# A change to a kernel

A Trainium2 kernel in raw Bass. Each change is traced through the code before it is run; then its result is given, and at the end why.

## The inputs

From the reference program:

~~~python
D_MODEL = 1024
BATCH = 1
SEQ = 512
DEPTH = 2
HEAD_DIM = 64
N_HEADS = 16
DIL_WINDOWS = (128, 512, 2048)
DIL_RATES = (1, 4, 16)
N_DIL = 3
N_KV_HEADS = 2
CMP_STRIDE = 16
CMP_LEN = 32
CMP_HIDDEN = 128
SEL_BLOCK = 64
N_SELECT = 16
SLIDE_WINDOW = 512
D_FF = 2816
Q_BLOCK = 128
ROPE_THETA = 10000.0
EPS = 1e-6
DEPTH_2 = 1
D_MIX = D_MODEL
D_LRU = D_MIX // 2
D_CONV = D_MIX - D_LRU
LRU_HEADS = 8
LRU_HEAD_DIM = D_LRU // LRU_HEADS
LRU_CONV_WIDTH = 4
LRU_C = 8.0
LRU_A_MIN = 0.9
LRU_A_MAX = 0.999
CONV_GROUPS = 8
CONV_GROUP_DIM = D_CONV // CONV_GROUPS
CONF_KERNEL = 31
PEER_HEADS = 8
PEER_N_KEYS = 128
PEER_N_EXPERTS = PEER_N_KEYS ** 2
PEER_D_QUERY = 256
PEER_HALF = PEER_D_QUERY // 2
PEER_TOPK = 16
PEER_BLOCK = 128
_drawn_inputs = setup_inputs
def setup_inputs(seed=0):
    out = dict(first_inputs(seed))
    for name, value in second_inputs(seed + 1).items():
        if name != "x":
            out[name + "_2"] = value
    return out
def setup_inputs(seed=0):
    import zlib
    import numpy as np
    out = dict(_drawn_inputs(seed))
    spreads = {}
    factors = {'a_q_gain': 6.881,
     'a_k_gain': 7.149,
     'kv_norm_g': 4.644,
     'kv_k_gain': 8.0,
     'b_q_gain': 8.0,
     'lru_b_rg_2': 36.591,
     'lru_b_ig_2': 7.661,
     'conf_norm_g_2': 13.964,
     'conf_norm_b_2': 15.289,
     'beta_lru_2': 17.473,
     'beta_conv_2': 18.682,
     'ffn_norm_g_2': 15.642,
     'final_norm_g_2': 8.694,
     'mix_norm_g_2': 2.744}
    for name, (base, spread) in spreads.items():
        noise = np.random.default_rng([zlib.crc32(name.encode()), seed]).standard_normal(out[name].shape)
        drawn = base * np.exp(spread * noise) if base else spread * noise
        out[name] = __import__('jax').numpy.asarray(drawn.astype(out[name].dtype))
    for name, factor in factors.items():
        out[name] = (out[name] * factor).astype(out[name].dtype)
    return out
~~~

## The kernel

This version passes the check below. Parts that the changes do not touch are left out, as marked.

~~~python
import concourse.bass as bass
import numpy as np
from concourse import mybir
from contextlib import ExitStack
F32 = mybir.dt.float32
F32R = mybir.dt.float32r
BF16 = mybir.dt.bfloat16
U32 = mybir.dt.uint32
ALU = mybir.AluOpType
ACT = mybir.ActivationFunctionType
AX = mybir.AxisListType
P = 128
T = 512
D = 1024
# ... lines 15 to 46 left out
def two_step(eng, count, body, start=0):
    pairs = count // 2
    if pairs > 1:
        with eng.Fori(0, pairs) as i:
            body(i, start)
            body(i, start + 1)
    else:
        for c in range(start, start + 2 * pairs):
            body(0, c)
    if count % 2:
        body(0, start + count - 1)
def load_slab(k, sp, i, c):
    if isinstance(i, int) and i * 2 + c >= N_SLABS:
        return
    sp.wait_ge(k.raw_free, 2 * i + c + 1)
    sp.dma_start(k.raw[:, c % 2, :], k.w_dram[bass.ds(2 * i + c, 1), :, :].rearrange("a p n -> (a p) n"),
                 ).then_inc(k.raw_in[c % 2], 16)
# ... lines 64 to 93 left out
class Ada:
# ... lines 95 to 113 left out
    def credit(self, ve):
        ve.sem_inc(self.s["used"], self.ring)
    def add(self, i, m):
        k, ve = self.k, self.k.nc.vector
# ... lines 118 to 122 left out
        k, ve = self.k, self.k.nc.vector
        ve.wait_ge(self.s["used"], 16 * i + 8 * half + 8 + self.ring)
        at = bass.ds(16 * i + 8 * (half + self.base), KT)
# ... lines 126 to 129 left out
        k, ve = self.k, self.k.nc.vector
# ... lines 131 to 145 left out
def stage_init(k, d):
    nc = k.nc
    with ExitStack() as ctx:
# ... lines 149 to 153 left out
        def _(sp):
# ... lines 155 to 157 left out
            load_slab(k, sp, 0, 0)
            load_slab(k, sp, 0, 1)
            sp.wait_ge(const, 32)
            sp.sem_inc(k.n["h"], KT)
        @blk.gpsimd
        def _(gp):
            ada.load_c(gp, d)
            for m in range(2 * KT):
                ada.load(gp, d, 0, m)
# ... lines 167 to 175 left out
        def _(pe):
            pe.sem_inc(k.slab_used, 2)
# ... lines 178 to 181 left out
        def _(ve):
            ve.sem_inc(k.raw_free, 2)
# ... lines 184 to 217 left out
    V = k.nc.vector
# ... lines 219 to 228 left out
def norm_high(k, act, stage, shift, between=None):
    for t in range(KT):
        act.wait_ge(k.n["scaled"], KT * k.heads + t + 1)
        k.nc.scalar.activation(k.xh[:, t, :], stage[:, t % 2, :], ACT.Identity,
                               bias=0.0 if shift is None else shift[:, t:t + 1]).then_inc(k.n["hi"], 1)
        if t == 2 and between:
            between()
def norm_low(k, ve, stage, gain, shift, rb, permuted=False, between=None):
    V = k.nc.vector
# ... lines 238 to 248 left out
    for t in range(KT):
# ... lines 250 to 252 left out
        V.scalar_tensor_tensor(k.xl[:, t, :], stage[:, t % 2, :], 0.0 if shift is None else shift[:, t:t + 1],
# ... lines 254 to 258 left out
def stage_ffn(k, name, norm, gate, d=None, ada_base=None):
# ... lines 260 to 264 left out
    with ExitStack() as ctx:
# ... lines 266 to 269 left out
        if ada_base is not None:
# ... lines 271 to 274 left out
        def up_steps(eng, body):
            with eng.Fori(0, 3) as i:
# ... lines 277 to 281 left out
        def _(sp):
            two_step(sp, n_in + n_out, lambda i, c: load_slab(k, sp, i, c), f + 2)
        if ada:
            @blk.gpsimd
            def _(gp):
                ada.load_c(gp, d)
                with gp.Fori(0, 3) as i:
                    for m in range(2 * KT):
                        ada.load(gp, d, i, m)
        @blk.scalar
        def _(act):
# ... lines 293 to 304 left out
            two_step(act, n_out - 1, lambda i, c: split_hi(k, i, c), f + n_in + 2)
# ... lines 306 to 310 left out
        def _(ve):
            ve.sem_inc(prod_ready, 2)
            ve.sem_inc(hid_lo, 2)
            if ada:
                ada.credit(ve)
            def up(i, c, it):
                making = ada is not None and it is not None
# ... lines 318 to 335 left out
            two_step(ve, n_out - 1, lambda i, c: split_lo(k, i, c), f + n_in + 2)
# ... lines 337 to 347 left out
        def _(pe):
            def up(i, c, it, first=False):
                slab_ready(k, i, f + c)
                pe.wait_ge(prod_ready, 2 * i + c + 1)
                for kt, half in ([(kt, half) for kt in range(KT) for half in range(2)] if first else
                                 [(kt, half) for half in range(2) for kt in range(KT)]):
                        if first:
# ... lines 355 to 361 left out
            with pe.Fori(0, 2) as i:
# ... lines 363 to 366 left out
            def down(i, c, first=False, last_one=False):
                slab_ready(k, i, f + n_in + c)
                for n, m in enumerate((4, 5, 6, 7, 0, 1, 2, 3) if first else LAST if last_one else range(KT)):
                    if first and m == 4:
                        pe.wait_ge(hid_lo, 4)
                    if first and m == 5 and ada:
                        pe.wait_ge(ada.s["read"], 6)
                    if first and m == 0:
                        pe.wait_ge(hid_lo, FT + 2)
                    for r in range(2):
                        t = bass.ds(4 * i + 2 * c + r, 1)
                        last = mm3(k, bank(k, m), (f + n_in + c) % 2, r * D + m * P,
                                   hh[:, t, :].rearrange("p a t -> p (a t)"), hl[:, t, :].rearrange("p a t -> p (a t)"),
                                   first and r == 0, last_one and r == 1)
# ... lines 381 to 389 left out
            down(0, 0, first=True)
            two_step(pe, n_out - 2, down, 1)
# ... lines 392 to 404 left out
def stage_project_dilated(k, d, hf, norm, qkT, vt, mask):
    nc = k.nc
    f = FIRST["qkv"] + 18 * hf
    with ExitStack() as ctx:
# ... lines 409 to 424 left out
        def _(sp):
# ... lines 426 to 430 left out
            two_step(sp, 18, lambda i, c: load_slab(k, sp, i, c), f + 2)
# ... lines 432 to 434 left out
        def _(pe):
            pe.sem_inc(s["tr"], 4)
            def group(g, first=False):
                for c in range(3):
                    for part in range(2):
                        slab_ready(k, 3 * g, f + 2 * c + part)
                        for r in range(NB):
                            if part == 0:
                                pe.wait_ge(s["freed"], 12 * g + 4 * c + r + 1)
                            for q in range(4):
                                kt = 4 * part + q
                                if first and c == 0 and r == 0:
# ... lines 447 to 462 left out
            if hf == 0:
                norm_spread(k, pe, SUM_BANK)
                group(0, True)
                with pe.Fori(0, 2) as g:
                    group(g + 1)
            else:
                with pe.Fori(0, 3) as g:
                    group(g)
        @blk.scalar
        def _(act):
            act.sem_inc(s["trc"], 4)
            if hf == 0:
                norm_high(k, act, rot, norm[1])
            with act.Fori(0, 3) as g:
# ... lines 477 to 491 left out
        def _(ve):
            V = nc.vector
            ve.sem_inc(s["freed"], 4)
# ... lines 495 to 497 left out
            with ve.Fori(0, 3) as g:
# ... lines 499 to 533 left out
def stage_attend_dilated(k, d, hf, qkT, vt, mask):
    nc = k.nc
    with ExitStack() as ctx:
# ... lines 537 to 552 left out
        def _(gp):
            nc.gpsimd.memset(qs[HD:P, 0], 0.0).then_inc(s["zero"], 1)
            nc.gpsimd.memset(qs[0:HD, 1], 0.0).then_inc(s["zero"], 1)
            gp.sem_inc(s["staged"], 2)
            with gp.Fori(1, 4) as hp:
                for h2 in range(2):
                    gp.wait_ge(s["scores"], 8 * hp + 4 * (h2 + 1))
# ... lines 560 to 562 left out
        def _(pe):
            pe.sem_inc(s["scores"], 8)
            pe.sem_inc(s["tr"], 4)
            pe.sem_inc(s["pv"], 2)
# ... lines 567 to 569 left out
            with pe.Fori(0, 4) as hp:
# ... lines 571 to 608 left out
        def _(act):
            act.sem_inc(s["ptc"], 2)
            rows, src = queries(1, 0)
            nc.scalar.activation(qs[rows, 1, :, :], src, ACT.Copy).then_inc(s["first1"], 1)
            with act.Fori(0, 4) as hp:
# ... lines 614 to 630 left out
        def _(ve):
            V = nc.vector
            ve.sem_inc(s["masked"], 2)
            ve.sem_inc(s["o"], 4)
            rows, src = queries(0, 0)
            V.tensor_copy(qs[rows, 0, :, :], src).then_inc(s["first0"], 1)
            with ve.Fori(0, 4) as hp:
                def masked(v):
# ... lines 639 to 641 left out
                    ve.sem_inc(s["turn"], 1)
# ... lines 643 to 665 left out
def stage_out_projection(k, name, gate, permuted=False, attention=True):
    nc = k.nc
    f = FIRST[name]
    with ExitStack() as ctx:
# ... lines 670 to 675 left out
        def _(sp):
# ... lines 677 to 679 left out
            for c in range(4):
                load_slab(k, sp, 0, f + 2 + c)
# ... lines 682 to 715 left out
        def _(ve):
# ... lines 717 to 720 left out
            for c in range(4):
                split_lo(k, 0, f + 1 + c)
                for half in range(2):
# ... lines 724 to 730 left out
                    if gate is None:
# ... lines 732 to 747 left out
def stage_shared_kv(k, d, mod):
# ... lines 749 to 751 left out
    with ExitStack() as ctx:
# ... lines 753 to 771 left out
        def _(sp):
# ... lines 773 to 775 left out
            for c in range(3):
                load_slab(k, sp, 0, f + 2 + c)
# ... lines 778 to 920 left out
def stage_project_nsa(k, d, norm, qT, gates, kT, vn, kcT, vc):
    nc = k.nc
    f = FIRST["wq"]
    with ExitStack() as ctx:
# ... lines 925 to 935 left out
        def _(sp):
            for dst, src in ((rope[:], d["rope_nat"]), (gains[:], d["gains"][:, 6:7, :]), (wg[:], d["w_gate"])):
                sp.dma_start(dst, src).then_inc(s["const"], 16)
            for c in range(4):
                load_slab(k, sp, 0, f + 2 + c)
# ... lines 941 to 1044 left out
def stage_attend_nsa(k, d, qT, gates, kT, vn, kcT, vc):
    nc = k.nc
    NC, U = 31, 4 * NB * 3
    with ExitStack() as ctx:
# ... lines 1049 to 1073 left out
        def _(gp):
            with gp.Fori(0, 4) as jp:
                for hd in range(4):
                    gp.wait_ge(s["scores"], U * jp + 12 * (hd + 1))
# ... lines 1078 to 1081 left out
                    gp.wait_ge(s["qhi"], 4 * jp + hd + 1)
                    gp.sem_inc(s["gturn"], 1)
# ... lines 1084 to 1086 left out
        def _(pe):
            pe.sem_inc(s["scores"], U)
            pe.sem_inc(s["tr"], 3)
            pe.sem_inc(s["pv"], 6)
            pe.wait_ge(s["klo"], 1)
            with pe.Fori(0, 4) as jp:
# ... lines 1093 to 1132 left out
        def _(act):
            act.sem_inc(s["ptc"], 3)
# ... lines 1135 to 1140 left out
            with act.Fori(0, 4) as jp:
# ... lines 1142 to 1162 left out
        def _(ve):
            V = nc.vector
            ve.sem_inc(s["masked"], 3)
# ... lines 1166 to 1174 left out
            ve.sem_inc(s["o"], 2)
            ve.wait_ge(s["const"], 32)
            with ve.Fori(0, 4) as jp:
                def masked(u):
# ... lines 1179 to 1181 left out
                    ve.sem_inc(s["turn"], 1)
# ... lines 1183 to 1228 left out
def conv_tap(k, glu, acc, n):
    V = k.nc.vector
    tap, t = divmod(n, BY_VE)
    if tap == 0:
        return V.tensor_scalar(acc[:, t, :], glu[:, t, 0:T], col(k, "cconv_w", t), col(k, "cconv_b", t), ALU.mult, ALU.add)
    return V.scalar_tensor_tensor(acc[:, t, :], glu[:, t, tap:tap + T], col(k, "cconv_w", 4 * tap + t),
                                  acc[:, t, :], ALU.mult, ALU.add)
def stage_mixer_in(k, d, norm, z, glu, acc):
    nc = k.nc
    f = FIRST["win"]
    with ExitStack() as ctx:
# ... lines 1240 to 1243 left out
        def _(sp):
            two_step(sp, 8, lambda i, c: load_slab(k, sp, i, c), f + 2)
        @blk.tensor
        def _(pe):
            def step(i, c, first=False):
                slab_ready(k, i, f + c)
                pe.wait_ge(s["read"], 2 * i + c + 1)
                for kt, half in ([(kt, half) for kt in range(KT) for half in range(2)] if first else
                                 [(kt, half) for half in range(2) for kt in range(KT)]):
                    if first:
# ... lines 1254 to 1260 left out
            two_step(pe, 6, step, 2)
        @blk.scalar
        def _(act):
# ... lines 1264 to 1270 left out
            act.sem_inc(s["read"], 2)
# ... lines 1272 to 1279 left out
        def _(ve):
# ... lines 1281 to 1292 left out
            for j, upto in enumerate(EARLY):
                if j > 0:
                    split_lo(k, 0, f + 5 + j)
                while n < upto:
                    if n >= BY_VE:
                        ve.wait_ge(s["tap"], n - BY_VE + 1)
                    conv_tap(k, glu, acc, n).then_inc(s["tap"], 1)
                    n += 1
    k.heads += 1
def stage_mixer(k, d, norm):
    nc = k.nc
    with ExitStack() as ctx:
        z = scratch(k, ctx, "mx_z", [P, 16, T])
        y = scratch(k, ctx, "mx_y", [P, 8, T])
        with ExitStack() as conv:
            glu = scratch(k, conv, "cv_glu", [P, 4, T + 2 * MARGIN])
            acc = scratch(k, conv, "cv_acc", [P, 4, T])
            stage_mixer_in(k, d, norm, z, glu, acc)
            stage_conv_branch(k, d, glu, acc, y)
# ... lines 1312 to 1314 left out
def stage_conv_branch(k, d, glu, acc, y):
    nc = k.nc
    with ExitStack() as ctx:
# ... lines 1318 to 1326 left out
        def _(act):
# ... lines 1328 to 1333 left out
            nc.scalar.activation(acc[:, 3, :], bank(k, 7), ACT.Identity, bias=col(k, "cconv_b", 3)).then_inc(s["acc3"], 1)
            for t in range(4):
                act.wait_ge(s["cen"], t + 1)
                nc.scalar.activation(sq[:, t, :], acc[:, t, :], ACT.Square).then_inc(s["sq"], 1)
# ... lines 1338 to 1340 left out
            for t in range(4):
                act.wait_ge(s["n"], t + 1)
                nc.scalar.activation(y[:, 4 + t, :], acc[:, t, :], ACT.Silu, scale=col(k, "cn_g", t),
                                     bias=col(k, "cn_b", t)).then_inc(s["y"], 1)
        @blk.tensor
        def _(pe):
# ... lines 1347 to 1351 left out
            for t in range(4):
# ... lines 1353 to 1356 left out
                nc.tensor.matmul(bank(k, t), gones[:], acc[:, t, :], start=True, stop=True).then_inc(s["mean"], 1)
# ... lines 1358 to 1361 left out
        def _(ve):
            V = nc.vector
            for n in range(EARLY[-1], BY_VE * TAPS):
# ... lines 1365 to 1367 left out
                conv_tap(k, glu, acc, n).then_inc(s["tap"], 1)
            for t in range(4):
                ve.wait_ge(s["mean"], t + 1)
                V.scalar_tensor_tensor(acc[:, t, :], bank(k, t), -1.0 / HD, acc[:, t, :], ALU.mult, ALU.add)\
# ... lines 1372 to 1375 left out
            for t in range(4):
# ... lines 1377 to 1379 left out
                V.tensor_tensor(acc[:, t, :], acc[:, t, :], sq[:, t, :], ALU.mult).then_inc(s["n"], 1)
def stage_lru_branch(k, d, z, y):
    nc = k.nc
    with ExitStack() as ctx:
# ... lines 1384 to 1430 left out
        def _(ve):
# ... lines 1432 to 1450 left out
            e, q, q2, acc, m = (ls[:, j, :] for j in (1, 2, 3, 4, 5))
# ... lines 1452 to 1455 left out
            step(V.tensor_scalar(acc, q2, 1.0 / 17, 1.0 / 15, ALU.mult, ALU.add))
            for c in (13, 11, 9, 7, 5, 3, 1):
                step(V.tensor_tensor(acc, acc, q2, ALU.mult))
                step(V.tensor_scalar(acc, acc, 1.0 / c, None, ALU.add))
            step(V.tensor_tensor(acc, acc, q, ALU.mult))
            step(V.tensor_scalar(m, col(k, "lam", 0, 8), 0.0, 8.0, ALU.min, ALU.mult))
            step(V.scalar_tensor_tensor(m, acc, -16.0, m, ALU.mult, ALU.add))
# ... lines 1463 to 1492 left out
def stage_two_norms(k, d, y):
# ... lines 1494 to 1496 left out
    with ExitStack() as ctx:
# ... lines 1498 to 1500 left out
        s = signals(k, ctx, "tn_", ("sq", "pool_sq", "sum", "all", "mean", "std", "r8", "rinv", "scaled", "hi"))
# ... lines 1502 to 1512 left out
        def _(gp):
# ... lines 1514 to 1516 left out
        def _(pe):
            pe.wait_ge(s["sum"], len(ADDS))
# ... lines 1519 to 1528 left out
        def _(ve):
            V = nc.vector
            for n, (first, t) in enumerate(ADDS):
                half = first // 4
                if t in BY_POOL:
                    ve.wait_ge(s["pool_sq"], BY_POOL.index(t) + 1)
                else:
                    ve.wait_ge(s["sq"], (2, 4, 5, 6)[n])
                if n < 2:
                    V.scalar_tensor_tensor(sums[:, half, :], sq[:, first, :], EPS * T / P, sq[:, t, :], ALU.add, ALU.add)\
                        .then_inc(s["sum"], 1)
                else:
                    ve.wait_ge(s["sum"], n - 1)
                    V.tensor_tensor(sums[:, half, :], sums[:, half, :], sq[:, t, :], ALU.add).then_inc(s["sum"], 1)
            ve.wait_ge(s["all"], 1)
            V.tensor_scalar(r8[:, 0, :], k.ps[:, 0:2 * NB], 1.0 / T, None, ALU.mult).then_inc(s["mean"], 1)
            ve.wait_ge(s["std"], 1)
            V.reciprocal(r8[:, 1, :], r8[:, 0, :]).then_inc(s["r8"], 1)
            ve.wait_ge(s["rinv"], 1)
            def low(t):
                ve.wait_ge(s["hi"], t + 1)
                V.tensor_tensor(k.xl[:, t, :], sq[:, t, :], k.xh[:, t, :].bitcast(F32), ALU.subtract)
            for t in range(KT):
                g = col(k, "beta_l", t) if t < 4 else col(k, "beta_c", t - 4)
                V.scalar_tensor_tensor(sq[:, t, :], y[:, t, :], g, bank(k, 1 + t // 4), ALU.mult, ALU.mult)\
                    .then_inc(s["scaled"], 1)
                if t > 1:
                    low(t - 2)
            low(KT - 2)
            low(KT - 1)
HEADS, TOPK = 8, 16
STEPS = 20
N_U = 64
AT_V = 8 + N_U
PLAIN = (14, 15, 16)
SPREAD_AT = 17
LAST_AT = SPREAD_AT + 40
TAIL_AT = LAST_AT + 4
# ... lines 1567 to 1583 stand in the diff
        made += [pq[c + 1], u[2 * c], u[2 * c + 1]]
    return made + list(u[14:])
def stage_peer(k, d, norm, out):
    nc = k.nc
    f = FIRST["peer"]
    NG = TD // 32
    with ExitStack() as ctx:
        def into(stack):
            return lambda name, shape, dt=F32: scratch(k, stack, name, shape, dt)
        sb = into(ctx)
        sel = sb("peer_sel", [P, NB, 3, P])
        ge_flat = sb("px_act", [P, 4 * TD])
        ge = ge_flat[:].rearrange("p (j c t) -> p j c t", j=2, c=2)
        norm_ring = ge_flat[:, 0:2 * T].rearrange("p (j t) -> p j t", j=2)
        rows, x_tok = sb("ph_rows", [P, ROWS, D]), sb("ph_x", [P, D])
        names, dots, wts = sb("ph_names", [P, P], U32), sb("ph_dots", [P, P]), sb("ph_w", [P, P])
        acc = bank(k, 6, D)
        h_tok = sb("px_h", [P, NB, D])
        fin = sb("px_fin", [P, 3, P])[:, :, 0:NB]
        iota = sb("pr_iota", [P, P])
        with ExitStack() as part:
            sb = into(part)
            keys = sb("pr_keys", [P, 16, P])
            qt = sb("pr_qt", [P, 2, 2, T])
            sc, sc2 = sb("pr_s", [P, 2, 2, NB, P]), sb("pr_s2", [P, 2, NB, P])
            v, ix, ixf = sb("pr_v", [P, NB, 2, 16]), sb("pr_ix", [P, NB, 2, 16], U32), sb("pr_ixf", [P, NB, 2, 16], BF16)
            cand, cand2 = sb("pr_c", [P, NB, 16, 16]), sb("pr_c2", [P, NB, 16, 16])
            top, pos = sb("pr_top", [P, NB, 16]), sb("pr_pos", [P, NB, 16], U32)
            part_u, part_f = sb("pr_pu", [P, 2, NB, 16], U32), sb("pr_pf", [P, 2, NB, 16], BF16)
            diff, ex, den = sb("pr_diff", [P, NB, 16]), sb("pr_ex", [P, NB, 16]), sb("pr_den", [P, 2, NB])
            eq, pr = sb("pr_eq", [P, NB, 16, 16], BF16), sb("pr_pr", [P, NB, 16, 16], BF16)
            iota16 = sb("pr_iota16", [P, 16], BF16)
        with ExitStack() as part:
            sb = into(part)
            g = sb("ps_g", [P, 2, P, 32])
            st = sb("ps_t", [P, 3, TD])
            a, b = sb("ps_a", [P, 4, 4, P]), sb("ps_b", [P, 4, 4, P])
            minus_i, minus_g, dist = sb("ps_mi", [P, TD]), sb("ps_mg", [P, TD]), sb("ps_dist", [P, P])
        with ExitStack() as part:
            sb = into(part)
            ai = sb("px_ai", [P, 2, 2, TD])
            gt = sb("px_g", [P, 2, NG, 4, 32])
            pd = sb("px_pd", [P, 2, TD])
            gh, gl = sb("px_gh", [P, 2, 2, TD], F32R), sb("px_gl", [P, 2, 2, TD], F32R)
            sq, ot, gain = sb("px_sq", [P, D]), sb("px_o", [P, 2, D]), sb("px_gain", [P, D])
        s = signals(k, ctx, "px_", (
            "const", "i16", "qc", "smm", "sc", "ch", "sub", "ex", "u", "ug", "chained", "tr", "st", "ab", "dist", "act_a", "mm",
            "g", "ht", "htc", "prod", "hi", "lo", "y", "sum", "sq", "mean", "std", "rinv", "o", "out0", "out1",
            "act_out", "act_free", "g_out", "g_free", "names", "row_used", "ht3", "htc3", "x_tok", "acc", "gelu", "w", "gain"))
        row_in = list(signals(k, ctx, "px_", [f"row{j}" for j in range(ROWS)]).values())
        a_in = list(signals(k, ctx, "px_", [f"ain{j}" for j in range(2)]).values())
        g_in = list(signals(k, ctx, "px_", [f"gin{j}" for j in range(2)]).values())
        blk = ctx.enter_context(nc.Block(no_gpsimd_drain=True))
        def spread_steps(eng, body, last):
            with eng.Fori(0, 5) as i:
                for n in range(8):
                    body(i, n)
            for n in range(4):
                last(n)
        def value_steps(eng, body, between=None):
            for c in range(1, 5):
                body(0, c)
            if between:
                between()
            with eng.Fori(0, 14) as i:
                for c in range(1, 5):
                    body(i + 1, c)
# ... lines 1651 to 1662 stand in the diff
                sp.wait_ge(s["o"], n + 1)
                sp.dma_start(out[r * P:(r + 1) * P, :], ot[:, n % 2, :]).then_inc(s[f"out{n % 2}"], 16)
            for j in range(2):
                sp.wait_ge(s[f"out{j}"], 16 * (NB // 2))
# ... lines 1667 to 1685 stand in the diff
            def load_gates(m):
                if m >= 2:
                    gp.wait_ge(s["prod"], 4 * m - 4)
                gp.dma_start(gt[:, m % 2].rearrange("p g i t -> p g (i t)"),
                             k.g_dram[:, :, 128 * m:128 * m + 128].rearrange("g p n -> p g n")).then_inc(g_in[m % 2], 16)
            def gather(count):
                for n in range(asked[0], min(asked[0] + count, N_OPS)):
                    if n >= ROWS:
                        gp.wait_ge(s["row_used"], n - ROWS + 1)
# ... lines 1695 to 1732 stand in the diff
                    load_act(j + 3)
                if j % 2 == 0 and j // 2 + 2 < N_U // 2:
                    load_gates(j // 2 + 2)
                gather(value_ops(j))
            assert asked[0] == N_OPS
        def query(pe, i, c, n):
            slab_ready(k, i, n)
            first = isinstance(i, int)
            for kt, half in ([(kt, half) for kt in range(KT) for half in range(2)] if first else
                             [(kt, half) for half in range(2) for kt in range(KT)]):
                if first:
                    norm_tile(k, pe, kt)
                last = mm3(k, bank(k, 6 + half), n % 2, kt * 256 + half * P, k.xh[:, kt, :], k.xl[:, kt, :],
                           kt == 0, kt == KT - 1)
            last.then_inc(k.slab_used, 1)
        def scores(pe, i, c):
            pe.wait_ge(s["qc"], 2 * i + c + 1)
            if not (isinstance(i, int) and 2 * i + c < 1):
                pe.wait_ge(s["sc"], 2 * i + c)
            for half in range(2):
                for r in range(NB):
                    last = nc.tensor.matmul(bank(k, 4 + half, P, r * P), qt[:, c % 2, half, r * P:(r + 1) * P],
                                            keys[:, bass.ds(4 * i + 2 * c + half, 1), :].rearrange("p a n -> p (a n)"),
                                            start=True, stop=True)
            last.then_inc(s["smm"], 1)
        def keys_of(pe, h, j, i, n, between=None):
            slab_ready(k, i, n)
            for half in range(2):
                pe.wait_ge(s["ug"], 4 * h + 2 * j + half + 1)
                for kt in range(KT):
                    last = mm3(k, bank(k, 2 * (j % 2) + half, TD), n % 2, kt * 256 + half * P, k.xh[:, kt, 0:TD],
                               k.xl[:, kt, 0:TD], kt == 0, kt == KT - 1)
                last.then_inc(k.slab_used if half else s["u"], 1)
                if between:
                    between(half)
        def gate_tokens(pe, i, q):
            pe.wait_ge(s["ab"], 16 * i + q + 1)
            pe.wait_ge(s["act_a"], 16 * i + q + 2)
# ... lines 1771 to 1775 left out
        def values(pe, h, j, first=False, final=False):
            pe.wait_ge(s["lo"], 4 * h + 2 * j + 2)
            slab_ready(k, h, f + AT_V + j)
            slot = (f + AT_V + j) % 2
            for r in ((2, 0, 1) if first else range(NBD)):
                if first and r < 2:
                    pe.wait_ge(s["ug"], 2 * (N_U - 2 + r) + 2 + 4)
                tok = slice(r * P, (r + 1) * P)
                for dh in range(2):
                    for half in range(2):
                        at = half * D + dh * T
                        hi, lo = gh[:, j % 2, half, tok], gl[:, j % 2, half, tok]
                        for n, (x, w) in enumerate(((hi, k.whi), (hi, k.wlo), (lo, k.whi))):
                            last = nc.tensor.matmul(bank(k, 2 * r + dh), x, w[:, slot, at:at + T],
                                                    start=first and half == 0 and n == 0,
# ... lines 1791 to 1796 left out
        def _(pe):
            pe.sem_inc(s["ug"], 4)
            pe.sem_inc(s["mm"], 4)
# ... lines 1800 to 1808 left out
            two_step(pe, 7, head)
            for j in PLAIN:
                keys_of(pe, 0, j, 0, f + 8 + j)
                if j == PLAIN[0]:
                    pe.wait_ge(s["qc"], HEADS)
                    for q in range(KT):
                        last = nc.tensor.transpose(bank(k, 6, P, q * P), k.h[:, q, NBD * P:NB * P], k.ident[:])
# ... lines 1816 to 1818 left out
            for j in range(3):
                for r in range(NBD):
                    last = nc.tensor.transpose(bank(k, 4 + j, P, r * P), sel[:, r, j, :], k.ident[:])
                last.then_inc(s["tr"], 1)
            def step(i, n):
                keys_of(pe, 4 * i, SPREAD_AT + n, 4 * i, f + 8 + SPREAD_AT + n, lambda half: gate_tokens(pe, i, 2 * n + half))
            def last_step(n):
# ... lines 1826 to 1828 left out
                keys_of(pe, 0, LAST_AT + n, 0, f + 8 + LAST_AT + n, between)
            spread_steps(pe, step, last_step)
            for half in range(2):
                keys_of(pe, 0, TAIL_AT + half, 0, f + 8 + TAIL_AT + half)
                for r in range(NBD):
                    if half == 0:
                        pe.wait_ge(s["g"], 4 * (TD // 16) + 4)
                    else:
                        pe.wait_ge(s["htc"], r + 1)
# ... lines 1838 to 1840 left out
            two_step(pe, N_U - TAIL_AT - 2, lambda i, c: keys_of(pe, i, c, i, f + 8 + c), TAIL_AT + 2)
            pe.wait_ge(s["htc"], 2 * NBD)
            values(pe, 0, 0, first=True)
            value_steps(pe, lambda i, c: values(pe, 2 * i, c))
            values(pe, 0, 63, final=True)
        @blk.scalar
        def _(act):
# ... lines 1848 to 1858 left out
            def gelu(h, j, i, n, half):
                if half == 0:
                    act.wait_ge(s["u"], 2 * h + j + 1)
                    act.wait_ge(s["act_free"], 2 * h + j + 1)
                else:
                    act.wait_ge(k.slab_used, 2 * i + n + 3)
                A(ge[:, j % 2, half, :], bank(k, 2 * (j % 2) + half, TD), ACT.Gelu_apprx_tanh).then_inc(s["ug"], 1)
# ... lines 1866 to 1876 left out
            def gates_out(i, q):
                act.wait_ge(s["mm"], 16 * i + q + 5)
                if q % 8 == 0:
                    act.wait_ge(s["g_free"], 2 * i + q // 8 + 1)
                dst = g[:, q // 8, :, 4 * (q % 8):4 * (q % 8) + 4].rearrange("p i t -> p t i")
                A(dst, bank(k, 4 + q % 4).rearrange("p (t i) -> p t i", t=4), ACT.Copy).then_inc(s["g"], 1)
            def his(h, j):
                for half in range(2):
                    act.wait_ge(s["prod"], 4 * h + 2 * j + half + 1)
                    if half == 0 and not (isinstance(h, int) and 2 * h + j < 2):
                        act.wait_ge(k.slab_used, 2 * h + f + AT_V + j + 1)
# ... lines 1888 to 1890 left out
            act.sem_inc(s["g"], 4)
# ... lines 1892 to 1902 left out
            two_step(act, 7, head)
            for j in PLAIN:
                split_hi(k, 0, f + 8 + j + 1)
                if j == PLAIN[1]:
                    act.wait_ge(s["ht3"], 1)
                    A(h_tok[:, NBD, :], bank(k, 6, D), ACT.Copy).then_inc(s["htc3"], 1)
# ... lines 1909 to 1913 left out
            A(minus_g[:], bank(k, 6, TD), ACT.Copy, scale=-1.0).then_inc(s["st"], 1)
            A(minus_i[:], bank(k, 4, TD), ACT.Copy, scale=-1.0).then_inc(s["st"], 1)
            act.wait_ge(s["st"], 5)
            act.sem_inc(s["act_a"], 1)
            for q in range(2):
                distance(0, q)
                own_token(0, q)
            def gates_of(i, q, ahead=True):
                if ahead:
                    distance(i, q + 2)
                gates_out(i, q)
                if ahead:
                    own_token(i, q + 2)
            def step(i, n):
                at = 4 * i, SPREAD_AT + n, 4 * i, f + 8 + SPREAD_AT + n
                split_hi(k, 4 * i, f + 8 + SPREAD_AT + n + 1)
                for half in range(2):
                    gelu(*at, half)
                    gates_of(i, 2 * n + half)
            def last_step(n):
                split_hi(k, 0, f + 8 + LAST_AT + n + 1)
                for half in range(2):
                    gelu(0, LAST_AT + n, 0, f + 8 + LAST_AT + n, half)
                    for q in range(4 * n + 2 * half, 4 * n + 2 * half + 2):
                        gates_of(5, q, q < 14)
            spread_steps(act, step, last_step)
            def tail(h, j):
                split_hi(k, h, f + 8 + j + 1)
                gelus(h, j, h, f + 8 + j)
            for half in range(2):
                tail(0, TAIL_AT + half)
                for r in range(NBD):
                    act.wait_ge(s["ht"], NBD * half + r + 1)
                    A(h_tok[:, r, T * half:T * half + T], bank(k, 4 + r), ACT.Copy).then_inc(s["htc"], 1)
            two_step(act, N_U - TAIL_AT - 3, tail, TAIL_AT + 2)
            split_hi(k, 0, f + AT_V)
            his(0, 0)
            gelus(0, 63, 0, f + 8 + 63)
# ... lines 1952 to 1963 stand in the diff
                act.wait_ge(s["mean"], n + 1)
                A(fin[:, 1, r:r + 1], fin[:, 1, r:r + 1], ACT.Sqrt).then_inc(s["std"], 1)
        @blk.vector
        def _(ve):
            V = nc.vector
            made = [0]
            def link(i, c, ins):
                made[0] += 1
                ins.then_inc(s["ch"], 1)
                ve.wait_ge(s["ch"], STEPS * (2 * i + c + 2) + made[0])
            tiles = [(r, h) for r in range(NB) for h in range(2)]
            def best_of_each(i, c):
                made[0] = 0
                ve.wait_ge(s["sc"], 2 * i + c + 1)
                V.tensor_copy(den[:, 0, 0:1], iota[:, 0:1])
                for r, h in tiles:
                    ins = V.max(v[:, r, h, 0:8], sc[:, c % 2, h, r, :])
                link(i, c, ins)
                V.tensor_copy(den[:, 0, 1:2], iota[:, 0:1])
                for r, h in tiles:
                    V.max_index(ix[:, r, h, 0:8], v[:, r, h, 0:8], sc[:, c % 2, h, r, :])
                    ins = V.match_replace(sc2[:, h, r, :], v[:, r, h, 0:8], sc[:, c % 2, h, r, :], -3e38)
                link(i, c, ins)
                V.tensor_copy(den[:, 0, 2:3], iota[:, 0:1])
                for r, h in tiles:
                    ins = V.max(v[:, r, h, 8:16], sc2[:, h, r, :])
                link(i, c, ins)
                V.tensor_copy(den[:, 0, 3:4], iota[:, 0:1])
                for r, h in tiles:
                    ins = V.max_index(ix[:, r, h, 8:16], v[:, r, h, 8:16], sc2[:, h, r, :])
                link(i, c, ins)
            def best_of_pairs(i, c):
                made[0] = 4
                V.tensor_copy(ixf[:], ix[:])
                link(i, c, V.tensor_tensor(cand[:], v[:, :, 0, :].unsqueeze(3).to_broadcast([P, NB, 16, 16]),
                                           v[:, :, 1, :].unsqueeze(2).to_broadcast([P, NB, 16, 16]), ALU.add))
                V.tensor_copy(den[:, 1, 0:1], iota[:, 0:1])
                flat = lambda x, r: x[:, r].rearrange("p a b -> p (a b)")
# ... lines 2002 to 2019 left out
            def names_and_gates(i, c):
# ... lines 2021 to 2032 left out
                V.scalar_tensor_tensor(names[:, at], sel[:, NBD, 0, at], float(P), sel[:, NBD, 1, at], ALU.mult, ALU.add)\
# ... lines 2034 to 2039 left out
                assert made[0] == STEPS
            def one_hots(i, q, at_i):
                if at_i is not None:
# ... lines 2043 to 2058 left out
            def row_ready(turns, i, n):
                ve.wait_ge(row_in[n % ROWS], 16 * (turns * i + n // ROWS + 1))
            def dot(turns, i, n):
                row_ready(turns, i, n)
                row = rows[:, n % ROWS, :]
                V.scalar_tensor_tensor(row, row, 1.0, x_tok[:], ALU.mult, ALU.mult,
                                       accum_out=dots[:, bass.ds(turns * ROWS * i + n, 1)]).then_inc(s["row_used"], 1)
            def add_row(turns, i, n):
                row_ready(turns, i, n)
                ve.wait_ge(s["row_used"], turns * ROWS * i + n)
                V.scalar_tensor_tensor(acc, rows[:, n % ROWS, :], wts[:, bass.ds(turns * ROWS * i + n - P, 1)], acc,
                                       ALU.mult, ALU.add).then_inc(s["row_used"], 1)
            def weigh(at, n, count):
                ve.wait_ge(s["gelu"], count)
                V.tensor_tensor(wts[:, at:at + n], wts[:, at:at + n], sel[:, NBD, 2, at:at + n], ALU.mult).then_inc(s["w"], 1)
            def lows(h, j):
                for half in range(2):
                    V.wait_ge(s["hi"], 4 * h + 2 * j + half + 1)
                    V.tensor_tensor(gl[:, j % 2, half, :], pd[:, half, :], gh[:, j % 2, half, :].bitcast(F32),
                                    ALU.subtract).then_inc(s["lo"], 1)
            ve.sem_inc(s["ch"], 2 * STEPS)
            norm_low(k, ve, norm_ring, norm[0], norm[1], 5, between=lambda: split_lo(k, 0, f + 1))
            ve.wait_ge(s["const"], 48)
            V.tensor_copy(iota16[:], iota[:, 0:16]).then_inc(s["i16"], 1)
            ve.wait_ge(s["i16"], 1)
            best_of_each(0, 0)
            def head(i, c):
                n = f + 1 + 3 * c
                split_lo(k, 3 * i, n + 1)
                best_of_pairs(i, c)
                split_lo(k, 3 * i, n + 2)
                names_and_gates(i, c)
                split_lo(k, 3 * i, n + 3)
                best_of_each(i, c + 1)
            two_step(ve, 7, head)
            split_lo(k, 0, f + 8 + PLAIN[0] + 1)
            best_of_pairs(0, 7)
            split_lo(k, 0, f + 8 + PLAIN[1] + 1)
            names_and_gates(0, 7)
            ve.sem_inc(s["chained"], 1)
            split_lo(k, 0, f + 8 + PLAIN[2] + 1)
            ve.wait_ge(s["htc3"], 1)
            V.scalar_tensor_tensor(x_tok[:], h_tok[:, NBD, :], k.r4[:, 1, NBD:NB], x_tok[:], ALU.mult, ALU.mult)\
                .then_inc(s["x_tok"], 1)
            ve.wait_ge(s["st"], 3)
            for q in range(4):
# ... lines 2105 to 2130 stand in the diff
                split_lo(k, 2 * i, f + AT_V + c + 1)
                if (c + 1) % 2 == 0:
                    V.wait_ge(g_in[((c + 1) // 2) % 2], 16 * i + 16 * ((c + 1) // 4) + 16)
                products(2 * i, c + 1)
# ... lines 2135 to 2160 stand in the diff
            assert at == N_OPS
            def add(n):
                r = ORDER[n]
                if r == NBD:
                    ve.wait_ge(s["row_used"], N_OPS)
                    V.tensor_tensor(h_tok[:, r, :], h_tok[:, r, :], acc, ALU.add).then_inc(s["sum"], 1)
                    return
                ve.wait_ge(s["y"], r + 1)
                V.tensor_tensor(h_tok[:, r, :], h_tok[:, r, :], k.ps[:, 2 * r * T:2 * (r + 1) * T], ALU.add).then_inc(s["sum"], 1)
            def finish(n):
                r = ORDER[n]
                ve.wait_ge(s["sq"], n + 1)
                V.tensor_scalar(fin[:, 1, r:r + 1], fin[:, 0, r:r + 1], 1.0 / D, EPS, ALU.mult, ALU.add).then_inc(s["mean"], 1)
                ve.wait_ge(s["std"], n + 1)
                V.reciprocal(fin[:, 2, r:r + 1], fin[:, 1, r:r + 1]).then_inc(s["rinv"], 1)
                ve.wait_ge(s["rinv"], n + 1)
                if n >= 2:
                    ve.wait_ge(s[f"out{n % 2}"], 16)
                V.scalar_tensor_tensor(ot[:, n % 2, :], h_tok[:, r, :], fin[:, 2, r:r + 1], gain[:], ALU.mult, ALU.mult)\
                    .then_inc(s["o"], 1)
            ve.wait_ge(s["gain"], 16)
            add(0)
            for n in range(1, NB):
                add(n)
                finish(n - 1)
            finish(NB - 1)
    k.heads += 1
def constants(np):
    f = np.float32
    inv = (f(10000.0) ** (-np.arange(32, dtype=f) / f(32))).astype(f)
    ang = (np.arange(T, dtype=f)[:, None] * inv[None, :]).astype(f)
    c, s = np.cos(ang).astype(f), np.sin(ang).astype(f)
    rope = np.stack([np.concatenate([c, c], 1), np.concatenate([-s, s], 1)], 1)
    m = np.arange(P)
    dist = 4 * (m[:, None, None] - m[None, None, :]) - (np.arange(7) - 3)[None, :, None]
    band = np.where((dist >= 0) & (dist <= 128), 0.0, NEG)
    diff = m[:, None] - m[None, :]
    rate4 = np.where(diff >= 0, 0.0, NEG)
# ... lines 2199 to 2234 left out
def build(nc, d, out):
# ... lines 2236 to 2238 left out
    with ExitStack() as ctx:
# ... lines 2240 to 2270 left out
        k.act_dram = nc.dram_tensor("act_dram", [64, P, 2 * TD], F32).ap()
        k.g_dram = nc.dram_tensor("gate_dram", [TD // 32, P, P * 32], F32).ap()
# ... lines 2273 to 2305 left out
    def put(name, a, at=0):
# ... lines 2307 to 2352 left out
~~~

## The check

Each version is built for the chip and then run in the instruction-level simulator with its race detector on. The run must end, and the outputs must be finite and agree with the reference within bounds. A version can fail by a data race, a semaphore race, a deadlock, NaN or inf, wrong values, a read of memory that it has not written, or a refusal by the build. The simulator fills memory that was never written with NaN and refuses most reads of bytes that still belong to an earlier tile.

## Change 1, to the kernel above

~~~diff
--- before.py
+++ after.py
@@ -1567,17 +1567,13 @@
 NBD = NB - 1
 TD = NBD * P
 ROWS = 4
-OPS_SPREAD = (2, 3, 2, 3, 2, 3, 2, 3)
-OPS_TAIL = (4, 4, 4)
-DOTS_EARLY = 5 * sum(OPS_SPREAD) + sum(OPS_TAIL)
-OPS_FIRST = (4, 3, 3, 3, 3)
+OPS_SPREAD = 3
+OPS_TAIL = (4, 4)
 N_OPS = 2 * P
 def value_ops(j):
-    if j < 5:
-        return OPS_FIRST[j]
-    if j < 13:
-        return 3
-    return 2 if j < 61 else 4 if j < 63 else 0
+    return 0 if j == 0 else 2 if j < 61 else 4 if j < 63 else 0
+def slab_of_keys(j):
+    return 2 + 3 * (j // 2) + j % 2 if j < 14 else 8 + j
 def peer_order(pq, u):
     made = [pq[0]]
     for c in range(7):
@@ -1651,12 +1647,42 @@
             for c in range(61, 63):
                 body(0, c)
         ORDER = (3, 0, 1, 2)
+        def store_act(sp, j):
+            sp.wait_ge(s["ug"], 2 * j + 2 + 4)
+            sp.dma_start(k.act_dram[j], ge[:, j % 2].rearrange("p c t -> p (c t)")).then_inc(s["act_out"], 16)
+        def free_act(sp, j):
+            sp.wait_ge(s["act_out"], 16 * j + 16)
+            sp.sem_inc(s["act_free"], 1)
+        def store_gates(sp, m):
+            sp.wait_ge(s["g"], 8 * m + 8 + 4)
+            sp.dma_start(k.g_dram[m], g[:, m % 2].rearrange("p i t -> p (i t)")).then_inc(s["g_out"], 16)
+        def free_gates(sp, m):
+            sp.wait_ge(s["g_out"], 16 * m + 16)
+            sp.sem_inc(s["g_free"], 1)
         @blk.sync
         def _(sp):
             sp.dma_start(keys[:], d["keys"]).then_inc(s["const"], 16)
             sp.dma_start(iota[:], d["iota"]).then_inc(s["const"], 16)
             sp.dma_start(x_tok[:], d["ffn_rows"]).then_inc(s["const"], 16)
-            two_step(sp, 134, lambda i, c: load_slab(k, sp, i, c), f + 2)
+            sp.sem_inc(s["act_free"], 2)
+            sp.sem_inc(s["g_free"], 2)
+            keys_at = {slab_of_keys(j): j for j in range(N_U)}
+            for m in range(2, AT_V + 64):
+                load_slab(k, sp, 0, f + m)
+                j = keys_at.get(m - 3)
+                if j is not None:
+                    if j > 0:
+                        free_act(sp, j - 1)
+                    if SPREAD_AT < j < TAIL_AT and (j - SPREAD_AT) % 4 == 0:
+                        free_gates(sp, (j - SPREAD_AT) // 4 - 1)
+                    store_act(sp, j)
+                    if j < LAST_AT and (j - SPREAD_AT) % 4 == 3 and j > SPREAD_AT:
+                        store_gates(sp, (j - SPREAD_AT) // 4)
+                    if LAST_AT <= j < TAIL_AT and (j - LAST_AT) % 2:
+                        store_gates(sp, 10 + (j - LAST_AT) // 2)
+                        free_gates(sp, 10 + (j - LAST_AT) // 2)
+                if m == 3 + slab_of_keys(N_U - 1) + 1:
+                    free_act(sp, N_U - 1)
             sp.wait_ge(s["prod"], 2)
             sp.dma_start(gain[:], d["fin_g"]).then_inc(s["gain"], 16)
             for n, r in enumerate(ORDER):
@@ -1667,19 +1693,8 @@
         @blk.gpsimd
         def _(gp):
             asked = [0]
-            def store_act(j):
-                gp.wait_ge(s["ug"], 2 * j + 2 + 4)
-                gp.dma_start(k.act_dram[j], ge[:, j % 2].rearrange("p c t -> p (c t)")).then_inc(s["act_out"], 16)
-            def free_act(j):
-                gp.wait_ge(s["act_out"], 16 * j + 16)
-                gp.sem_inc(s["act_free"], 1)
-            def store_gates(m):
-                gp.wait_ge(s["g"], 8 * m + 8 + 4)
-                gp.dma_start(k.g_dram[m], g[:, m % 2].rearrange("p i t -> p (i t)")).then_inc(s["g_out"], 16)
-            def free_gates(m):
-                gp.wait_ge(s["g_out"], 16 * m + 16)
-                gp.sem_inc(s["g_free"], 1)
             def load_act(j):
+                gp.wait_ge(s["act_free"], j + 1 + 2)
                 if j >= 2:
                     gp.wait_ge(s["prod"], 2 * j - 2)
                 gp.dma_start(ai[:, j % 2].rearrange("p c t -> p (c t)"), k.act_dram[j]).then_inc(a_in[j % 2], 16)
@@ -1695,38 +1710,16 @@
                     gp.indirect_dma_start(rows[:, n % ROWS, :], None, d["peer_u" if n < P else "peer_v"],
                                           bass.IndirectOffsetOnAxis(names[:, n % P:n % P + 1], 0)).then_inc(row_in[n % ROWS], 16)
                     asked[0] = n + 1
-            gp.sem_inc(s["act_free"], 2)
-            gp.sem_inc(s["g_free"], 2)
-            for j in range(SPREAD_AT):
-                if j > 0:
-                    free_act(j - 1)
-                store_act(j)
             gp.wait_ge(s["names"], HEADS)
             gather(ROWS)
-            for n in range(44):
-                free_act(SPREAD_AT + n - 1)
-                if n < 40:
-                    gather(OPS_SPREAD[n % 8])
-                    if n % 4 == 0 and n > 0:
-                        store_gates(n // 4 - 1)
-                    if n % 4 == 1 and n > 1:
-                        free_gates(n // 4 - 1)
-                else:
-                    if n in (40, 42):
-                        store_gates(9 + (n - 40) // 2)
-                    if n in (41, 43):
-                        free_gates(9 + (n - 41) // 2)
-                store_act(SPREAD_AT + n)
-            store_gates(11)
-            free_act(TAIL_AT - 1)
-            free_gates(11)
+            for n in range(40):
+                gather(OPS_SPREAD)
+            gather(OPS_TAIL[0])
+            gp.wait_ge(s["g_free"], 12 + 2)
             for c in range(2):
                 load_gates(c)
                 load_act(c)
-            for n in range(3):
-                gather(OPS_TAIL[n])
-                store_act(TAIL_AT + n)
-                free_act(TAIL_AT + n)
+            gather(OPS_TAIL[1])
             load_act(2)
             for j in range(63):
                 if j + 3 < N_U:
@@ -1952,12 +1945,12 @@
             def gelu_rows(at, n):
                 act.wait_ge(s["row_used"], at + n)
                 A(wts[:, at:at + n], dots[:, at:at + n], ACT.Gelu_apprx_tanh).then_inc(s["gelu"], 1)
-            gelu_rows(0, DOTS_EARLY)
+            gelu_rows(0, P)
             def value_step(h, j):
                 split_hi(k, h, f + AT_V + j + 1)
                 his(h, j + 1)
             value_step(0, 0)
-            value_steps(act, lambda i, c: value_step(2 * i, c), lambda: gelu_rows(DOTS_EARLY, P - DOTS_EARLY))
+            value_steps(act, lambda i, c: value_step(2 * i, c))
             for n, r in enumerate(ORDER):
                 act.wait_ge(s["sum"], n + 1)
                 A(sq[:], h_tok[:, r, :], ACT.Square, accum_out=fin[:, 0, r:r + 1]).then_inc(s["sq"], 1)
@@ -2105,26 +2098,25 @@
                 one_hots(0, q, None)
             ve.wait_ge(s["x_tok"], 1)
             def step(i, n):
-                turns, at = sum(OPS_SPREAD) // ROWS, sum(OPS_SPREAD[:n])
                 split_lo(k, 4 * i, f + 8 + SPREAD_AT + n + 1)
                 for q in range(2):
                     one_hots(i, 2 * n + 4 + q, 16 * i + 2 * n + q + 5)
-                for m in range(OPS_SPREAD[n]):
-                    dot(turns, i, at + m)
+                for m in range(OPS_SPREAD):
+                    dot(8 * OPS_SPREAD // ROWS, i, OPS_SPREAD * n + m)
             def last_step(n):
                 split_lo(k, 0, f + 8 + LAST_AT + n + 1)
                 if n < 3:
                     for q in range(4):
                         one_hots(5, 4 * n + 4 + q, 80 + 4 * n + q + 5)
             spread_steps(ve, step, last_step)
-            at = 5 * sum(OPS_SPREAD)
+            at = 40 * OPS_SPREAD
             for n in range(3):
                 split_lo(k, 0, f + 8 + TAIL_AT + n + 1)
                 if n == 2:
                     V.wait_ge(g_in[0], 16)
                     products(0, 0)
                     lows(0, 0)
-                for m in range(OPS_TAIL[n]):
+                for m in range(OPS_TAIL[n] if n < 2 else 0):
                     dot(0, 0, at)
                     at += 1
             def value_step(i, c, turns, at, of, ops):
@@ -2135,26 +2127,23 @@
                 for m in range(ops):
                     if m == 1:
                         lows(2 * i, c + 1)
-                    (dot if at + m < P and turns == 0 else add_row)(turns, of, at + m)
+                    add_row(turns, of, at + m)
                 if ops < 2:
                     lows(2 * i, c + 1)
-            at = DOTS_EARLY
-            for c in range(5):
+            assert at == P
+            value_step(0, 0, 0, at, 0, value_ops(0))
+            ve.wait_ge(s["htc"], 2 * NBD)
+            V.memset(acc, 0.0).then_inc(s["acc"], 1)
+            weigh(0, P, 1)
+            ve.wait_ge(s["w"], 1)
+            ve.wait_ge(s["acc"], 1)
+            for c in range(1, 5):
                 value_step(0, c, 0, at, 0, value_ops(c))
                 at += value_ops(c)
-            assert at == P
-            weigh(0, DOTS_EARLY, 1)
-            ve.wait_ge(s["htc"], 2 * NBD)
-            V.memset(acc, 0.0).then_inc(s["acc"], 1)
-            weigh(DOTS_EARLY, P - DOTS_EARLY, 2)
-            ve.wait_ge(s["w"], 2)
-            ve.wait_ge(s["acc"], 1)
-            for first, turns in ((1, 2), (3, 12)):
-                ops = [value_ops(4 * first + c) for c in range(1, 5)]
-                with ve.Fori(0, turns) as i:
-                    for c in range(1, 5):
-                        value_step(i + first, c, sum(ops) // ROWS, at + sum(ops[:c - 1]), i, ops[c - 1])
-                at += turns * sum(ops)
+            with ve.Fori(0, 14) as i:
+                for c in range(1, 5):
+                    value_step(i + 1, c, 2, at + 2 * (c - 1), i, value_ops(c))
+            at += 14 * 8
             for c in range(61, 63):
                 value_step(0, c, 0, at, 0, value_ops(c))
                 at += value_ops(c)
~~~

### Trace

1. Hunks in order.
- Constants: `OPS_SPREAD = 3`, `OPS_TAIL = (4, 4)`, new `value_ops` (0, then 2, then 4 at j=61 and 62) and `slab_of_keys`.
- SP: takes over the stores of `ge` and `g` to `act_dram` and `g_dram`, plus increments of `act_free` and `g_free`. The slab loads are unrolled.
- Pool: loses those stores. `load_act` gains a wait on `act_free`, and the loads follow a wait on `g_free`. Gather counts change.
- ScalarE: a single `gelu_rows(0, P)`.
- VectorE: new dot schedule over `rows` and `dots`; all 128 dots precede the value steps. `acc` memset and `weigh` move after value step 0.

2. Counts. Pool asks 4 + 40*3 + 4 = 128, then 4 more, which gives 132. The loop adds 0 + 60*2 + 2*4 = 128, capped at 256, so `assert asked[0] == N_OPS` holds. VectorE does 120 spread dots and 4 + 4 tail dots, so `assert at == P` holds. It then makes 8 + 112 + 8 = 128 adds, which ends at 256.

3. Row indices in loops. `8 * OPS_SPREAD // ROWS` is 6, so dot n of trip i waits for 16*(6i + n//4 + 1) and writes column 24i+n. Trip 4, n=23 is row 119: wait 16*30, slot 3. Row 119 is the 30th use of slot 3. Value loop: turns 2, base 136, trip 13, c=4, m=1 is 143 + 104 = 247. Its wait is 16*(26+35+1)=992, and 247//4+1 = 62, so that matches. Rows 248..255 follow at c=61 and 62.

4. Which slab holds keys j? `peer_order` puts u[2c] at 2+3c and u[2c+1] at 3+3c, and j=14 at 22. `slab_of_keys` gives 2, 3, 5, 6, ..., 21, 22, so it agrees. The SP loop loads m=2..135, the same 134 slabs, with the same parity and waits.

5. Can SP stall on `store_act(j)` while gelu(j) needs a later slab? The store follows the load of slab s+3, which needs the splits through s+1. gelu(j) needs keys on slab s, plus `act_free >= j+1`, which means j-2 freed. That free is issued at slab_of_keys(j-1)+3, before `store_act(j-1)`. For j=2: `free_act(0)` is at m=6, and loading slab 6 needs the split of slab 4, ahead of keys 2 on slab 5. For j=40 (slab 48): free 38 at m=50. In the spread step ScalarE issues split s+1 and then gelu(j), so nothing in it needs slab s+4. The ScalarE order inside `head` is left out; the printed part shows nothing that would make a gelu await a slab so far ahead.

6. Gates. Step S=j-17 leaves 2(S+1) gate blocks done, so store m is ready at S=4m+3, the placement used for m=0..9. The last steps make four each: m=10 at j=58, m=11 at j=60, as coded. Frees 0..9 come at j=21..57 and frees 10 and 11 directly after their stores: 12 frees + 2 = 14, which is what Pool waits for. ScalarE at block m needs m-2 freed: block 11 (j=59) needs free 9, given at j=57. Block 10 needs free 8 at j=53. No cycle.

7. Are the completion waits ambiguous? `free_act(j-1)` waits for 16j before `store_act(j)` is issued, so one store is in flight on `act_out`. On `g_out`, free m always comes before store m+1. The Trainium skill warns that two DMAs in flight sharing one semaphore can satisfy a wait early; here neither semaphore has two.

8. DRAM read after write now crosses queues. `load_act(j)` waits for `act_free >= j+3`, i.e. frees 0..j, each after the full count of 16(j+1). `load_gates` follows `g_free >= 14`, after all 12 stores landed. That closes both, as the full increment means the data landed.

9. Overlaid SBUF: `ai` and `gt` share space with `ps_g` and part of `pr_*`. Does the first Pool load come too early? `g_free >= 14` implies `g >= 100` and the final `g_out`. Each gate copy follows `mm`, which follows `ab` and `act_a`, so the one-hot and distance users are finished. Gelu 60 precedes the last gate copies on ScalarE. Ordered.

10. Pool blocked on `g_free`: can VectorE starve? Rows up to 127 are requested before that wait. Request 127 needs `row_used >= 124`, the tail n=0 dots, which need the split of slab 70, loaded at m=70 before store 59. Dots 124..127 run at n=1. At n=2, `g_in[0]` needs frees 10 and 11 from j=60; `load_act(0)` and `load_act(1)` precede the gather of 128..131, so `products(0, 0)` can run. `load_act(2)` needs `prod >= 2`, given there.

11. End of keys. ScalarE runs `his(0, 0)` before gelu 63. It needs `prod`, which step 10 supplies. gelu 63 needs `act_free >= 64`, i.e. free 61, given at m=73 before store 62. Store 63 is at m=74, whose load needs split 72, issued before `his`. Free 63 comes at m=75 after load 75, which needs split 73; split 73 awaits key slab 71, which waits for no free of 63. `act_free` reaches 66, enough for `load_act(63)`.

12. `gelu_rows(0, P)` waits for `row_used >= 128`, reached at VectorE tail n=1. VectorE value step 0 has zero ops and calls `lows(0, 1)`, waiting on `his(0, 1)`, which follows the gelu rows. No reverse wait exists.

13. `acc` on banks 6 and 7: `htc >= 6` orders the memset behind the h transposes and copies in banks 4..6, and behind the ScalarE gate copies earlier on that queue. PE values use banks 0..5. The first add has `w >= 1`, `acc >= 1` and `row_used >= 128`; later adds wait on the prior `row_used`.

14. Pool value loop: iteration j needs at most `row_used` 128+S(j), S(j) being the ops summed through j, all from VectorE step j. That step's rows were requested by iteration j-1, since 132+S(j-1) is at least 128+S(j). `load_act(j + 3)` needs products(j+1), done before those ops.

15. Weighing: the riskiest access is Pool reading DRAM that SP stored, into overlaid SBUF. The lines `gp.wait_ge(s["act_free"], j + 1 + 2)` and `gp.wait_ge(s["g_free"], 12 + 2)` close it. The remaining risk is a stall through the unprinted `head` order. The forecast is a pass.

Verdict before the run: it passes the check (chance of passing: 85 in 100).

### Result

The version passed the check. It also gave the right result on a Trainium2 chip.

## Why change 1 passed

A near version deadlocked:

~~~text
DeadlockException: Deadlock detected!
simulate(): machine quiescent with 7 timeline(s) still parked — deadlock:
  The program has branches, so an instruction said to be still to come may never run.
  Core 0: PL is stuck at I-19144 (DMACopy, kernel.py:1704): px_g_free (Sem249) is 13 and must be >= 14. Everything found on this core that adds to it has run; SP I-18477 (EventSemaphore, just before kernel.py:62) is the last in program order.
[cut]
~~~

From that version to this one:

~~~diff
--- before.py
+++ after.py
@@ -1674,6 +1674,6 @@
                     if j > 0:
                         free_act(sp, j - 1)
-                    if j >= SPREAD_AT + 4 and (j - SPREAD_AT) % 4 == 0 and j < TAIL_AT:
-                        free_gates(sp, (j - SPREAD_AT) // 4 - 1) if j < LAST_AT else None
+                    if SPREAD_AT < j < TAIL_AT and (j - SPREAD_AT) % 4 == 0:
+                        free_gates(sp, (j - SPREAD_AT) // 4 - 1)
                     store_act(sp, j)
                     if j < LAST_AT and (j - SPREAD_AT) % 4 == 3 and j > SPREAD_AT:
~~~

The place most easily broken is the hand-over of gate blocks. SP now stores `g` and adds to `g_free`, and Pool reads `g_dram` only after `gp.wait_ge(s["g_free"], 12 + 2)`. SP adds 2 first, so all twelve `free_gates` must run.

The line `if SPREAD_AT < j < TAIL_AT and (j - SPREAD_AT) % 4 == 0` fires at j = 21, 25, ..., 57: ten times, m = 0 to 9. The branch `LAST_AT <= j < TAIL_AT` with `(j - LAST_AT) % 2` adds m = 10 at j = 58 and m = 11 at j = 60. The sum is 2 + 12 = 14.

The near version guarded the call with `if j < LAST_AT else None`. LAST_AT is 57, so j = 57 and `free_gates(sp, 9)` were lost: 2 + 9 + 2 = 13. The message says just that: `px_g_free` is 13, must be >= 14, and everything found that adds to it has run. ScalarE was not held by the loss, since block 11 asks only 12, reached with the free at j = 58.

The deciding rule is a count from the code, confirmed by the message. That each free follows landed data rests on `sp.wait_ge(s["g_out"], 16 * m + 16)` with one store in flight, and on the Trainium skill's DMA page: only the full increment means all data landed.

The trace in hindsight. The forecast was right. Step 6 decided it: ten frees at j = 21..57 plus two, 12 + 2 = 14, the very count the near version missed. Steps 7 and 8 close the reads through DRAM.

Step 10 is false in "frees 10 and 11 from j=60": free 10 comes at j = 58, and only free 11 at j = 60. Its conclusion stands.

Step 5 rested on the left-out `head` lines of ScalarE; the passing run ends that doubt for a stall there. The passing run, with the race detector on, also agrees with steps 9 and 13 about the overlaid buffers and banks 6 and 7. The trace named no second fault.

To carry over. When stores and their credits move to another engine's unrolled loop, list the index of every credit, above all at the boundary between two conditions, and compare the total with the constant that the consumer waits for.
